# A change to a kernel

A Trainium2 kernel in raw Bass. Each change is traced through the code before it is run; then its result is given, and at the end why.

## The inputs

From the reference program:

~~~python
D_MODEL = 2048
BATCH = 1
SEQ = 256
DEPTH = 1
CHUNK = 64
Q_BLOCK = 128
MEM_LEN = 256
EPS = 1e-6
CONV_WIDTH = 1024
SHORT_CONV_K = 3
DIFF_HEADS = 8
DIFF_QK_DIM = 64
DIFF_V_DIM = 2 * DIFF_QK_DIM
DIFF_QK_WIDTH = DIFF_HEADS * 2 * DIFF_QK_DIM
DIFF_WIDTH = DIFF_HEADS * DIFF_V_DIM
CROSS_HEADS = 4
CROSS_HEAD_DIM = 256
CROSS_WIDTH = CROSS_HEADS * CROSS_HEAD_DIM
N_BRANCH = 3
D_FF = 5632
FFN_CONV_K = 3
IN_SPLITS = (CONV_WIDTH, CONV_WIDTH, CONV_WIDTH, DIFF_QK_WIDTH, DIFF_QK_WIDTH, DIFF_WIDTH, CROSS_WIDTH)
IN_WIDTH = sum(IN_SPLITS)
IN_OFFSETS = tuple(int(o) for o in np.cumsum(IN_SPLITS)[:-1])
kernel_name = "hybrid_gated_conv_diffattn_memxattn_block"
_drawn_inputs = setup_inputs
def setup_inputs(seed: int = 0) -> dict:
    key = jax.random.key(seed)
    ks = jax.random.split(key, 26)
    def nrm(k, shape, scale):
        return jax.random.normal(k, shape, jnp.float32) * scale
    def gain(k, shape):
        return 1.0 + 0.05 * jax.random.normal(k, shape, jnp.float32)
    L, D = DEPTH, D_MODEL
    return {
        "x": nrm(ks[0], (BATCH, SEQ, D), 1.0),
        "mem": nrm(ks[1], (BATCH, MEM_LEN, D), 1.0),
        "g_mix_pre": gain(ks[2], (L, D)),
        "w_in": nrm(ks[3], (L, D, IN_WIDTH), D ** -0.5),
        "w_gate": nrm(ks[4], (L, D, N_BRANCH * D), D ** -0.5),
        "b_gate": nrm(ks[5], (L, N_BRANCH * D), 0.02),
        "conv_w": nrm(ks[6], (L, SHORT_CONV_K, CONV_WIDTH), SHORT_CONV_K ** -0.5),
        "w_conv_out": nrm(ks[7], (L, CONV_WIDTH, D), CONV_WIDTH ** -0.5),
        "lambda_q1": nrm(ks[8], (L, DIFF_QK_DIM), 0.1),
        "lambda_k1": nrm(ks[9], (L, DIFF_QK_DIM), 0.1),
        "lambda_q2": nrm(ks[10], (L, DIFF_QK_DIM), 0.1),
        "lambda_k2": nrm(ks[11], (L, DIFF_QK_DIM), 0.1),
        "g_diff_sub": gain(ks[12], (L, DIFF_V_DIM)),
        "w_diff_out": nrm(ks[13], (L, DIFF_WIDTH, D), DIFF_WIDTH ** -0.5),
        "g_mem": gain(ks[14], (L, D)),
        "w_mem_kv": nrm(ks[15], (L, D, 2 * CROSS_WIDTH), D ** -0.5),
        "w_cross_out": nrm(ks[16], (L, CROSS_WIDTH, D), CROSS_WIDTH ** -0.5),
        "w_o": nrm(ks[17], (L, D, D), D ** -0.5),
        "g_mix_post": gain(ks[18], (L, D)),
        "g_ffn_pre": gain(ks[19], (L, D)),
        "w_up": nrm(ks[20], (L, D, 2 * D_FF), D ** -0.5),
        "ffn_conv_w": nrm(ks[21], (L, FFN_CONV_K, 2 * D_FF), FFN_CONV_K ** -0.5),
        "w_down": nrm(ks[22], (L, D_FF, D), D_FF ** -0.5),
        "g_ffn_post": gain(ks[23], (L, D)),
    }
def setup_inputs(seed=0):
    import zlib
    import numpy as np
    out = dict(_drawn_inputs(seed))
    spreads = {}
    factors = {'b_gate': 8.0, 'lambda_k1': 8.0, 'lambda_q2': 8.0, 'g_mem': 8.0}
    for name, (base, spread) in spreads.items():
        noise = np.random.default_rng([zlib.crc32(name.encode()), seed]).standard_normal(out[name].shape)
        drawn = base * np.exp(spread * noise) if base else spread * noise
        out[name] = __import__('jax').numpy.asarray(drawn.astype(out[name].dtype))
    for name, factor in factors.items():
        out[name] = (out[name] * factor).astype(out[name].dtype)
    return out
~~~

## The kernel

This version passes the check below. Parts that the changes do not touch are left out, as marked.

~~~python
from contextlib import ExitStack
import concourse.bass as bass
from concourse import mybir
F32 = mybir.dt.float32
F32R = mybir.dt.float32r
ALU = mybir.AluOpType
ACT = mybir.ActivationFunctionType
AX = mybir.AxisListType
P = 128
NT = 2
TOK = NT * P
CW = 512
BPC = CW // P
KB = 2
RING = 4
# ... lines 16 to 21 stand in the diff
                       g_ffn_pre, w_up, ffn_conv_w, w_down, g_ffn_post, out):
    D = x.shape[2]
    CONV = conv_w.shape[2]
    FF = w_down.shape[1]
# ... lines 26 to 29 left out
    DK = D // P
    HK = CONV // P
    FK = FF // P
    NCH = D // CW
    NUP = FF // CW
    GATE_OF = (0, 2, 1)
    assert x.shape[1] == TOK and mem.shape[1] == TOK and DIFF == DH * P and CONV == DIFF == CROSS
# ... lines 37 to 47 left out
    CB = DK // KB
# ... lines 49 to 53 left out
    N_O = N_BR + 3 * NCH * SB
    N_UP = N_O + NCH * CB
    N_DN = N_UP + 2 * NUP * CB
    E_BR = NP // 2
    E_O = E_BR + 3 * NCH
    E_UP = E_O + NCH // 2
    E_DN = E_UP + NUP
    with ExitStack() as ctx:
        def sem(name):
            return ctx.enter_context(nc.semaphore(name))
        K = 1024
        base = -(-nc.sbuf_base // 32) * 32
        CONST, CONST_SIZE = 48 * K, 3 * K + 512
        RA = CONST + CONST_SIZE
        RB = RA + 32 * K
        RD = RB + 32 * K
        RC = RD + 76 * K
        ctx.enter_context(nc.sbuf_tensor("arena", [P, (RC + 16 * K) // 4], F32))
        def at(name, offset, shape, dt=F32):
            return nc.alloc_sbuf_tensor_at(name, shape, dt, offset=base + offset)
        raw = [at(f"raw{s}", 4 * K * s, [P, KB, CW]) for s in range(RING)]
        w_hi = [at(f"w_hi{s}", 16 * K + 4 * K * s, [P, KB, CW], F32R) for s in range(RING)]
        w_lo = [at(f"w_lo{s}", 32 * K + 4 * K * s, [P, KB, CW], F32R) for s in range(RING)]
# ... lines 77 to 85 left out
        ident = const("ident", [P, P])
        NV = 2 * DK + 3 * HK + 1
        gmem_v = const("gmem_v", [P, DK])
# ... lines 89 to 112 left out
        lam_inv = const("lam_inv", [P, NT])
        sq_o = const("sq_o", [P, NT])
        ms_o = const("ms_o", [P, NT])
        r_o = const("r_o", [P, NT])
        table_warm = const("table_warm", [P, NT])
        g_pre_v, g_ffn_v = vecs[:, 0:DK], vecs[:, DK:2 * DK]
        taps_v = vecs[:, 2 * DK:2 * DK + 3 * HK]
# ... lines 120 to 125 stand in the diff
        memT_lo = at("memT_lo", RB + 16 * K, [P, DK, TOK], F32R)
        qT = at("qT", RB, [P, HK, TOK])
        kT = at("kT", RB + 8 * K, [P, HK, TOK])
        v_tok = at("v_tok", RB + 16 * K, [P, NT, DIFF])
        xqT = at("xqT", RB + 24 * K, [P, HK, TOK])
        mixT_hi = at("mixT_hi", RB, [P, DK, TOK], F32R)
        mixT_lo = at("mixT_lo", RB + 16 * K, [P, DK, TOK], F32R)
        mem_sb = at("mem_sb", RC, [P, NT, D])
# ... lines 134 to 170 left out
        up_scaled_sb = at("up_scaled_sb", RB + 88 * K, [P, BPC, TOK])
        r_diag = at("r_diag", RB + 96 * K, [P, NT, P])
        ones = at("ones", RB + 97 * K, [P, P])
        r_row = at("r_row", RB + 104 * K + 2 * K, [P, TOK])
        conv_g = at("conv_g", RB + 92 * K, [P, BPC, TOK])
        conv_v = at("conv_v", RB + 96 * K, [P, BPC, TOK])
        prod = at("prod", RB + 100 * K, [P, BPC, TOK])
# ... lines 178 to 188 stand in the diff
        raw_in = [sem(f"raw_in{s}") for s in range(RING)]
        stream_pace = sem("stream_pace")
        norm_pace = sem("norm_pace")
        hi_ready = sem("hi_ready")
        lo_ready = sem("lo_ready")
# ... lines 194 to 199 stand in the diff
        rms_mean = sem("rms_mean")
        lam_mul, lam_dot, lam_e, lam_ready = (sem(n) for n in ("lam_mul", "lam_dot", "lam_e", "lam_ready"))
        turned_done = sem("turned_done")
        turned_read = sem("turned_read")
        tap0, tap1 = sem("tap0"), sem("tap1")
        yconv_hi, yconv_lo = sem("yconv_hi"), sem("yconv_lo")
        x_scores, x_top, x_exp, x_norm, x_inv = (sem(n) for n in ("x_scores", "x_top", "x_exp", "x_norm", "x_inv"))
        x_pT, x_pT_sb, x_oT, x_hi, x_lo, x_max = (sem(n) for n in ("x_pT", "x_pT_sb", "x_oT", "x_hi", "x_lo", "x_max"))
        d_qk, d_scores, d_mask, d_max, d_top, d_exp = (sem(n) for n in ("d_qk", "d_scores", "d_mask", "d_max", "d_top", "d_exp"))
        d_inv, d_scaled, d_a, d_aT, d_aT_sb, d_o = (sem(n) for n in ("d_inv", "d_scaled", "d_a", "d_aT", "d_aT_sb", "d_o"))
        d_sq, d_ms, d_r, d_on, d_oT, d_hi, d_lo = (sem(n) for n in ("d_sq", "d_ms", "d_r", "d_on", "d_oT", "d_hi", "d_lo"))
# ... lines 211 to 216 stand in the diff
        block = ctx.enter_context(nc.Block())
        def cols(w, k0, c0):
            return w[0, k0 * P:(k0 + KB) * P, bass.ds(c0, CW)].rearrange("(c p) n -> p c n", p=P)
# ... lines 220 to 223 left out
        def _(sp):
            def load(n, i, w, k0, c0):
                if not isinstance(n, int) or n + i >= RING:
                    sp.wait_ge(lo_ready, n + i - RING + 1)
# ... lines 228 to 233 stand in the diff
                                 (vec_rows[2 * DK:2 * DK + 3 * HK, :], conv_w[0].rearrange("k (b p) -> (k b) p", p=P)),
                                 (vec_rows[2 * DK + 3 * HK:NV, :], g_diff_sub)):
                    sp.dma_start(dst, src).then_inc(vec_in, 16)
                sp.dma_start(up_rows[0:2 * FK, :, :], ffn_conv_w[0].rearrange("k (b p) -> b k p", p=P)).then_inc(up_rows_in, 16)
                for n, l in enumerate((lambda_q1, lambda_k1, lambda_q2, lambda_k2)):
# ... lines 239 to 253 stand in the diff
                        g = i - NCH
                        sp.dma_start(x_sb[:, :, g * CW:(g + 1) * CW],
                                     x[0, :, g * CW:(g + 1) * CW].rearrange("(t p) n -> p t n", p=P)).then_inc(x_in[g], 16)
            def branch_step(r, j):
                q = NCH * r + j
                n = N_BR + SB * q
                for i in range(CB):
                    load(n, i, w_gate, i * KB, GATE_OF[r] * D + j * CW)
                    if r == 1 and isinstance(j, int) and i in (5, 7):
                        t = (5, 7).index(i)
                        sp.wait_ge(block_done, N_BR + SB * NCH)
                        sp.dma_start(x_res[:, t, :], x[0, t * P:(t + 1) * P, :]).then_inc(xres_in, 16)
                    if i == 4:
                        sp.wait_ge(evacuated[0], E_BR + q)
                        if not isinstance(q, int):
                            sp.sem_inc(stream_pace, 1)
                        sp.dma_start(bias_bc[:], b_gate[0, bass.ds(GATE_OF[r] * D + j * CW, CW)].partition_broadcast(P)).then_inc(bias_in, 16)
                for i in range(OB):
                    load(n, CB + i, (w_conv_out, w_cross_out, w_diff_out)[r], i * KB, j * CW)
            for r in range(3):
                branch_step(r, 0)
                if r == 2:
                    sp.wait_ge(block_done, N_BR + SB * 2 * NCH)
                    sp.dma_start(g_post[:], g_mix_post[0, :].partition_broadcast(P)).then_inc(gpost_in, 16)
# ... lines 278 to 287 left out
            def down_chunk(j):
                for i in range(DB):
                    load(N_DN + DBV * j, i, w_down, i * KB, j * CW)
                    if i == 6 and isinstance(j, int):
                        sp.wait_ge(block_done, N_DN)
                        sp.dma_start(g_last[:], g_ffn_post[0, :].partition_broadcast(P)).then_inc(glast_in, 16)
# ... lines 294 to 296 left out
            for g in range(NCH):
                for t in range(NT):
                    sp.wait_ge(out_ready, NT * g + t + 1)
                    sp.dma_start(out[0, t * P:(t + 1) * P, g * CW:(g + 1) * CW],
                                 y_down[:, t, g * CW:(g + 1) * CW]).then_inc(out_stored, 16)
            sp.wait_ge(out_stored, 16 * NT * NCH)
        @block.gpsimd
        def _(pool):
            nc.gpsimd.memset(ident[:], 0.0).then_inc(zero_ready, 1)
# ... lines 306 to 310 left out
            def rms(dst, sums, width):
                nc.gpsimd.tensor_scalar(mean_sq[:], sums, 1.0 / width, EPS, ALU.mult, ALU.add).then_inc(rms_mean, 1)
                rms_count[0] += 1
                pool.wait_ge(rms_mean, rms_count[0])
                nc.gpsimd.tensor_tensor(dst, mean_sq[:], minus_half[:], ALU.pow).then_inc(rms_ready, 1)
# ... lines 316 to 320 left out
            def head(h):
# ... lines 322 to 326 left out
                pool.sem_inc(norm_pace, 1)
                nc.gpsimd.tensor_scalar(ms_o[:], sq_o[:], 1.0 / P, EPS, ALU.mult, ALU.add).then_inc(d_ms, 1)
# ... lines 329 to 340 left out
            pool.wait_ge(down_sum, 1)
            rms(r_out[:], sq_down[:], D)
        @block.scalar
# ... lines 344 to 349 stand in the diff
                act.wait_ge(raw_in[i % RING], 4 * n + 16 * (i // RING + 1) if landed is None else landed)
# ... lines 351 to 359 stand in the diff
                        last.then_inc(prep_hi, 1)
            def row_squares(n, src, dst, t):
                if n:
                    act.wait_ge(squares, n)
                nc.scalar.activation(junk_wide[:], src[:, t, :], ACT.Square, accum_out=dst[:, t:t + 1]).then_inc(squares, 1)
            def evacuate(c, n_end, dst, scale):
                act.wait_ge(block_done, n_end)
                for t in range(NT):
                    last = nc.scalar.activation(dst[:, t, :], ACC[c % 2][:, t, :], ACT.Copy, scale=scale[:, t:t + 1])
                last.then_inc(evacuated[c % 2], 1)
            def after_projection(c):
                name, half = proj[c]
                s = slice(half * CW, (half + 1) * CW)
                n_end = (c + 1) * CB
# ... lines 374 to 381 left out
                elif name == "cc":
                    if half:
                        act.wait_ge(evacuated[(c - 1) % 2], (c - 1) // 2 + 1)
                    evacuate(c, n_end, cc_sb, r_x)
                elif name != "cv":
                    if TI[proj[c]]:
                        act.wait_ge(turned_done, TI[proj[c]])
                    evacuate(c, n_end, stage, r_mem if name == "mk" else r_x)
            def first_tap(k, dst, taps):
                act.wait_ge(turned_done, k + 1)
                for b in range(BPC):
                    last = nc.scalar.activation(dst[:, b, :], TURN[:, b, :], ACT.Copy, scale=taps[b])
                last.then_inc(tap0, 1)
            def cross_exp(h):
                act.wait_ge(x_top, h + 1)
                for t in range(NT):
                    last = nc.scalar.activation(p_cross[:, t, :], PS[:, 6, t * TOK:(t + 1) * TOK], ACT.Exp,
                                                bias=neg_top[:, 0, t:t + 1], scale=CHD ** -0.5,
# ... lines 400 to 409 stand in the diff
                        g = (i + 1) // 2
                        prepare(g, g, (TURN, SCORE_T)[g % 2], gmem_v, memT_hi)
                    if c == 0 and i >= 6:
                        row_squares(i - 6, mem_sb, sq_mem, i - 6)
                    if (c, i) in X_PREP:
                        g = X_PREP.index((c, i))
                        if g == 0:
                            act.wait_ge(const_ready, 3)
                        prepare(NCH + g, g, SCORE_T, g_pre_v, hT_hi)
# ... lines 419 to 430 left out
                    if i == 6 and c and proj[c - 1][0] == "cb":
                        hp = proj[c - 1][1]
                        act.wait_ge(turned_read, TI[proj[c - 1]] + 1)
                        nc.scalar.activation(y_conv_hi[:, BPC * hp:BPC * (hp + 1), :], y_tmp[:], ACT.Copy).then_inc(yconv_hi, 1)
                    h = c - CROSS_STEP
                    if 0 <= h < CH:
                        if i == 4:
                            cross_exp(h)
                        if i == 7:
                            act.wait_ge(x_pT, h + 1)
                            nc.scalar.activation(p_crossT[:], PS[:, 7, :].rearrange("p (a b) -> p a b", a=NT), ACT.Copy).then_inc(x_pT_sb, 1)
                        if i == 7:
                            act.wait_ge(x_oT, h + 1)
                            nc.scalar.activation(y_cross_hi[:, 2 * h:2 * h + 2, :],
                                                 PS[:, 6, :].rearrange("p (a b) -> p a b", a=2), ACT.Copy).then_inc(x_hi, 1)
            def merge_hi(j):
                act.wait_ge(turned_done, T_MERGE + j + 1)
                nc.scalar.activation(mixT_hi[:, bass.ds(BPC * j, BPC), :], TURN, ACT.Copy, scale=0.5).then_inc(mix_hi, 1)
            def branch_step(r, j, jp):
                q = NCH * r + j
                n = N_BR + SB * q
                for i in range(SB):
# ... lines 453 to 457 left out
                    if r < 2:
# ... lines 459 to 466 left out
                        if i == 7:
                            act.wait_ge(d_aT, q + 1)
                            nc.scalar.activation(a_diffT[:], PS[:, 4, 0:3 * P], ACT.Copy).then_inc(d_aT_sb, 1)
# ... lines 470 to 479 left out
                    if i == 11:
                        act.wait_ge(evacuated[0], E_BR + q + 1)
                        act.wait_ge(evacuated[1], E_BR + q)
# ... lines 483 to 487 left out
            def mix_squares(c):
                act.wait_ge(block_done, N_O + CB * (c + 1))
# ... lines 490 to 494 left out
            for c in range(NCH):
                for i in range(CB):
                    split(N_O + CB * c, i)
                    if i == 3 and c:
# ... lines 499 to 510 stand in the diff
                if i == 7:
                    act.wait_ge(prod_done, AHEAD + j + 1)
                    nc.scalar.activation(act_hi[:, bass.ds(BPC * j, BPC), :], prod[:], ACT.Copy).then_inc(act_hi_done, 1)
            def up_step(j, jp):
                n = N_UP + 2 * CB * j
                for i in range(CB):
                    split(n, i)
                    if jp is not None:
                        value_done(jp, i)
                    elif i == 2:
                        mix_squares(NCH - 1)
                        for g in range(NCH):
                            prepare(2 * NCH + g, g, (SCORE_T, TURN)[g % 2], g_ffn_v, h2_hi)
                        for t in range(NT):
                            act.wait_ge(mix_sq, NT * NCH + t)
# ... lines 526 to 536 stand in the diff
                        up_first_tap(2 * j, conv_g, BPC * j)
                    if i == 6:
                        act.wait_ge(up_conv, 2 * j + 1)
                        nc.scalar.activation(conv_g[:], conv_g[:], ACT.Silu).then_inc(silu_done, 1)
            up_step(0, None)
            with act.Fori(1, NUP) as j:
                up_step(j, j - 1)
            def down_squares(jp):
                act.wait_ge(block_done, N_DN + DBV * (jp + 1))
                for t in range(NT):
                    act.wait_ge(down_sq, AHEAD + NT * jp + t)
                    nc.scalar.activation(down_junk[:], PS[:, bass.ds(NT * jp + t, 1), :].rearrange("p a n -> p (a n)"), ACT.Square,
                                         accum_out=sq_part2[:, t, bass.ds(jp, 1)]).then_inc(down_sq, 1)
            def down_chunk(j, jp):
                for i in range(DB):
                    split(N_DN + DBV * j, i, down_landed(j, i), 1 if i < DB - 1 else 1 + DBV - DB)
                    if jp is None:
                        value_done(NUP - 1, i)
                    elif i == 3:
# ... lines 556 to 559 left out
            down_squares(NCH - 1)
        @block.vector
        def _(dve):
            def split(n, i, inc=1):
# ... lines 564 to 571 stand in the diff
                    last = nc.vector.scalar_tensor_tensor(out=lo[:, kb, :], in0=src[:, b, :], scalar=gains[:, kb:kb + 1],
                                                          in1=hi[:, kb, :].bitcast(F32), op0=ALU.mult, op1=ALU.subtract)
                    if b % KB == KB - 1:
                        last.then_inc(prep_lo, 1)
            dve.sem_inc(prod_done, AHEAD)
# ... lines 577 to 584 stand in the diff
                nc.vector.tensor_copy(up_taps[:], PS[:, 3, 0:6 * FK].rearrange("p (k b) -> p k b", k=3)).then_inc(const_ready, 1)
                dve.wait_ge(const_ready, 3)
                nc.vector.tensor_scalar(g_sub[:], vecs[:, NV - 1:NV], 1.0 - LAMBDA_INIT, None, ALU.mult).then_inc(const_ready, 1)
                dve.wait_ge(lam_in, 64)
                nc.vector.tensor_tensor(lam_prod[:], lam_rows[:, 0:4:2, :], lam_rows[:, 1:4:2, :], ALU.mult).then_inc(lam_mul, 1)
                dve.wait_ge(lam_mul, 1)
                nc.vector.tensor_reduce(lam_dots[:], lam_prod[:], AX.X, ALU.add).then_inc(lam_dot, 1)
            def turned_conv(k, dst, taps):
                dve.wait_ge(tap0, conv_count(k) + 1)
                for b in range(BPC):
                    last = nc.vector.scalar_tensor_tensor(out=dst[:, b, 1:TOK], in0=TURN[:, b, 0:TOK - 1], scalar=taps(1, b),
                                                          in1=dst[:, b, 1:TOK], op0=ALU.mult, op1=ALU.add)
# ... lines 597 to 604 left out
            def after_projection(c, i):
                name, half = proj[c]
                k = TI.get(proj[c])
                s = slice(half * BPC, (half + 1) * BPC)
                if i == 3 and name == "cv":
                    dve.wait_ge(turned_done, k)
                    dve.wait_ge(evacuated[(c - 1) % 2], (c - 1) // 2 + 1)
                    dve.wait_ge(block_done, (c + 1) * CB)
# ... lines 613 to 615 left out
                    last.then_inc(evacuated[c % 2], 1)
                if i == 5 and name == "cv":
                    turned_conv(k, convT[:, s, :], lambda m, b: taps_v[:, m * HK + half * BPC + b:m * HK + half * BPC + b + 1])
                if i == 5 and name in ("mk", "xq", "dq", "dk"):
                    dve.wait_ge(turned_done, k + 1)
                    dst = {"mk": mkT, "xq": xqT, "dq": qT, "dk": kT}[name]
                    nc.vector.tensor_copy(dst[:, s, :], TURN).then_inc(turned_read, 1)
                if i == 5 and name == "cb":
                    dve.wait_ge(turned_done, k + 1)
                    if half == 0:
# ... lines 626 to 628 left out
                    nc.vector.tensor_tensor(y_tmp[:], TURN, convT[:, s, :], ALU.mult).then_inc(turned_read, 1)
                if i == 6 and name == "cb":
                    dve.wait_ge(yconv_hi, half + 1)
                    nc.vector.tensor_tensor(y_conv_lo[:, s, :], y_tmp[:], y_conv_hi[:, s, :].bitcast(F32),
# ... lines 633 to 639 stand in the diff
                        g = (i + 1) // 2
                        prepare(g, g, (TURN, SCORE_T)[g % 2], gmem_v, memT_hi, memT_lo)
                    if c == 1 and i == 0:
                        constants()
                    if (c, i) in X_PREP:
                        g = X_PREP.index((c, i))
                        prepare(NCH + g, g, SCORE_T, g_pre_v, hT_hi, hT_lo)
                    if c == 2 and i == 0:
                        dve.wait_ge(lam_e, 1)
                        nc.vector.scalar_tensor_tensor(out=minus_lam[:], in0=lam_exp[:, 1:2], scalar=LAMBDA_INIT, in1=lam_exp[:, 0:1],
                                                       op0=ALU.subtract, op1=ALU.subtract).then_inc(lam_ready, 1)
                    h = c - CROSS_STEP
                    if 0 <= h < CH:
# ... lines 653 to 667 left out
                        if i == 7:
                            dve.wait_ge(x_hi, h + 1)
                            nc.vector.tensor_tensor(y_cross_lo[:, 2 * h:2 * h + 2, :], PS[:, 6, :].rearrange("p (a b) -> p a b", a=2),
                                                    y_cross_hi[:, 2 * h:2 * h + 2, :].bitcast(F32), ALU.subtract).then_inc(x_lo, 1)
            def gate_product(r, jp, q_prev):
                dve.wait_ge(block_done, N_BR + SB * (q_prev + 1))
                dve.wait_ge(gate_ready, q_prev + 1)
                first = r == 0
                for t in range(NT):
                    dst = merged[:, t, bass.ds(jp * CW, CW)] if first else gated[:, t, :]
                    last = nc.vector.scalar_tensor_tensor(out=dst, in0=gate_tanh[:, t, :], scalar=1.0, in1=ACC[1][:, t, :],
                                                          op0=ALU.add, op1=ALU.mult)
                last.then_inc(evacuated[1], 1)
                if not first:
                    dve.wait_ge(evacuated[1], E_BR + q_prev + 1)
# ... lines 683 to 685 left out
                    nc.vector.tensor_tensor(m if r == 1 else stage[:], m, gated[:], ALU.add).then_inc(gated_sum, 1)
                    dve.wait_ge(gated_sum, q_prev - NCH + 1)
            def merge_lo(j):
                dve.wait_ge(mix_hi, j + 1)
                nc.vector.scalar_tensor_tensor(out=mixT_lo[:, bass.ds(BPC * j, BPC), :].rearrange("p a t -> p (a t)"),
                                               in0=TURN.rearrange("p a t -> p (a t)"), scalar=0.5,
                                               in1=mixT_hi[:, bass.ds(BPC * j, BPC), :].bitcast(F32).rearrange("p a t -> p (a t)"),
                                               op0=ALU.mult, op1=ALU.subtract).then_inc(turned_read, 1)
            def branch_step(r, j, rp, jp):
                q = NCH * r + j
                n = N_BR + SB * q
                for i in range(SB):
# ... lines 698 to 731 left out
                    if i == 11:
                        dve.wait_ge(block_done, n + CB)
# ... lines 734 to 739 left out
                        last.then_inc(evacuated[0], 1)
                    if r < 2 and i == 11:
                        dve.wait_ge(d_hi, q + 1)
                        nc.vector.scalar_tensor_tensor(out=y_diff_lo[:, bass.ds(q, 1), :].rearrange("p a t -> p (a t)"), in0=PS[:, 4, 0:TOK],
                                                       scalar=g_sub[:, 0:1],
                                                       in1=y_diff_hi[:, bass.ds(q, 1), :].bitcast(F32).rearrange("p a t -> p (a t)"),
                                                       op0=ALU.mult, op1=ALU.subtract).then_inc(d_lo, 1)
# ... lines 747 to 752 left out
            def mix_out(c):
# ... lines 754 to 759 left out
                last.then_inc(evacuated[c % 2], 1)
            for c in range(NCH):
                for i in range(CB):
                    split(N_O + CB * c, i)
                    if i == 3:
                        if c:
                            mix_out(c - 1)
                        else:
# ... lines 768 to 778 stand in the diff
                for b in range(BPC):
                    last = nc.vector.scalar_tensor_tensor(out=dst[:, b, 1:TOK], in0=up_scaled_sb[:, b, 0:TOK - 1], scalar=taps(1, b),
                                                          in1=dst[:, b, 1:TOK], op0=ALU.mult, op1=ALU.add)
                last.then_inc(tap1, 1)
                dve.wait_ge(tap1, k + 3)
                for b in range(BPC):
                    last = nc.vector.scalar_tensor_tensor(out=dst[:, b, 2:TOK], in0=up_scaled_sb[:, b, 0:TOK - 2], scalar=taps(0, b),
# ... lines 786 to 793 stand in the diff
                    dve.wait_ge(up_conv, 2 * j + 2)
                    dve.wait_ge(silu_done, j + 1)
                    dve.wait_ge(act_lo_done, AHEAD + j)
                    nc.vector.tensor_tensor(prod[:], conv_g[:], conv_v[:], ALU.mult).then_inc(prod_done, 1)
                if i == 7:
                    dve.wait_ge(act_hi_done, j + 1)
                    nc.vector.tensor_tensor(act_lo[:, bass.ds(BPC * j, BPC), :], prod[:],
                                            act_hi[:, bass.ds(BPC * j, BPC), :].bitcast(F32), ALU.subtract).then_inc(act_lo_done, 1)
            def new_x():
                dve.wait_ge(mix_sq, NT * NCH)
                nc.vector.tensor_reduce(sq_mix[:], sq_part[:], AX.X, ALU.add).then_inc(mix_sum, 1)
                mix_out(NCH - 1)
                dve.wait_ge(evacuated[1], E_UP)
                dve.wait_ge(evacuated[0], E_UP)
# ... lines 808 to 820 left out
            def up_step(j, jp):
                n = N_UP + 2 * CB * j
                for i in range(CB):
                    split(n, i)
                    if jp is not None:
                        value_done(jp, i)
                    elif i == 2:
                        new_x()
                    elif i == 4:
                        dve.wait_ge(rms_ready, 4)
                        nc.vector.memset(ones[:], 1.0)
                        for t in range(NT):
                            last = nc.vector.tensor_scalar(r_diag[:, t, :], ident[:], r_h2[:, t:t + 1], None, ALU.mult)
# ... lines 834 to 841 stand in the diff
            with dve.Fori(1, NUP) as j:
                up_step(j, j - 1)
            def down_out(jp):
                dve.wait_ge(down_sq, AHEAD + NT * (jp + 1))
                for t in range(NT):
                    last = nc.vector.tensor_tensor(y_down[:, t, bass.ds(jp * CW, CW)],
                                                   PS[:, bass.ds(NT * jp + t, 1), :].rearrange("p a n -> p (a n)"),
                                                   g_last[:, bass.ds(jp * CW, CW)], ALU.mult)
                last.then_inc(down_y, 1)
            def down_chunk(j, jp):
                for i in range(DB):
                    split(N_DN + DBV * j, i, 1 if i < DB - 1 else 1 + DBV - DB)
                    if jp is None:
                        value_done(NUP - 1, i)
# ... lines 856 to 862 left out
            nc.vector.tensor_reduce(sq_down[:], sq_part2[:], AX.X, ALU.add).then_inc(down_sum, 1)
# ... lines 864 to 866 left out
            for g in range(NCH):
                s = slice(g * CW, (g + 1) * CW)
                for t in range(NT):
                    nc.vector.scalar_tensor_tensor(out=y_down[:, t, s], in0=y_down[:, t, s], scalar=r_out[:, t:t + 1],
                                                   in1=x_res[:, t, s], op0=ALU.mult, op1=ALU.add).then_inc(out_ready, 1)
        @block.tensor
        def _(pe):
            def multiply(n, i, nblk, hi, lo, acc, inc=1):
                pe.wait_ge(lo_ready, n + i + 1)
                for c in range(KB):
                    k = KB * i + c
                    first, last_k = k == 0, k == KB * nblk - 1
                    for t in range(NT):
                        s = slice(t * P, (t + 1) * P)
                        o = acc(t)
                        a_hi, a_lo, b_hi, b_lo = hi[:, k, s], lo[:, k, s], w_hi[i % RING][:, c, :], w_lo[i % RING][:, c, :]
                        nc.tensor.matmul(o, a_hi, b_hi, start=first, stop=False)
# ... lines 884 to 895 stand in the diff
                if g >= 2:
                    pe.wait_ge(prep_lo, 2 * (g - 1))
                pe.wait_ge(mem_in[g], 16)
                turn(mem_sb[:, :, g * CW:(g + 1) * CW], (TURN, SCORE_T)[g % 2], prep_turned)
            def turn_constants():
                pe.wait_ge(vec_in, 64)
                pe.wait_ge(up_rows_in, 16)
                nc.tensor.transpose(PS[:, 2, 0:NV], vec_rows[0:NV, :], ident[0:NV, 0:NV])
# ... lines 904 to 911 stand in the diff
                if c >= 2:
                    pe.wait_ge(evacuated[c % 2], c // 2)
                elif c == 1:
                    pe.wait_ge(const_ready, 3)
                on_mem = name in ("mk", "mv")
                for i in range(CB):
                    if c == 0 or c == NCH:
                        pe.wait_ge(prep_lo, (0 if c == 0 else 2 * NCH) + i + 1)
                    multiply(c * CB, i, CB, memT_hi if on_mem else hT_hi, memT_lo if on_mem else hT_lo, lambda t: acc[:, t, :])
                    if i == 1 and c and proj[c - 1] in TI:
                        k = TI[proj[c - 1]]
                        pe.wait_ge(evacuated[(c - 1) % 2], (c - 1) // 2 + 1)
# ... lines 924 to 931 stand in the diff
                        g = X_PREP.index((c, i + 4))
                        pe.wait_ge(x_in[g], 16)
                        pe.wait_ge(prep_lo, 2 * (NCH + g))
                        turn(x_sb[:, :, g * CW:(g + 1) * CW], SCORE_T, prep_turned)
                    h = c - CROSS_STEP
                    if 0 <= h < CH:
                        if i == 0:
# ... lines 939 to 941 left out
                            for t in range(NT):
                                for kk in range(2):
                                    last = nc.tensor.matmul(PS[:, 6, t * TOK:(t + 1) * TOK], xqT[:, 2 * h + kk, t * P:(t + 1) * P],
# ... lines 945 to 965 left out
            def branch_step(r, j, jp):
                q = NCH * r + j
                n = N_BR + SB * q
                pe.wait_ge(evacuated[0], E_BR + q)
                for i in range(SB):
                    if i < CB:
                        multiply(n, i, CB, hT_hi, hT_lo, lambda t: ACC[0][:, t, :])
                    else:
                        if i == CB:
                            pe.wait_ge(evacuated[1], E_BR + q)
# ... lines 976 to 980 left out
                    if r < 2:
# ... lines 982 to 993 left out
                        if i == 4:
                            pe.wait_ge(d_aT_sb, q + 1)
                            if isinstance(q, int) and q == 0:
                                pe.wait_ge(evacuated[1], E_BR)
# ... lines 998 to 1000 left out
                            nc.tensor.matmul(PS[:, 5, P:2 * P], a_diffT[:, 2 * P:3 * P], v1, start=False, stop=True).then_inc(d_o, 1)
# ... lines 1002 to 1006 left out
            def multiply_out(n, i, hi, lo):
                pe.wait_ge(lo_ready, n + i + 1)
# ... lines 1009 to 1015 left out
                last.then_inc(block_done, 1)
# ... lines 1017 to 1021 left out
            for c in range(NCH):
                acc = ACC[c % 2]
                pe.wait_ge(evacuated[c % 2], E_O + c // 2)
# ... lines 1025 to 1030 left out
            def multiply_up(n, i, half):
                pe.wait_ge(lo_ready, n + i + 1)
                for c in range(KB):
                    k = KB * i + c
                    for b in range(BPC):
# ... lines 1036 to 1064 stand in the diff
                if g % 2:
                    pe.wait_ge(turned_read, T_UP)
                if g >= 2:
                    pe.wait_ge(prep_lo, 4 * NCH + 2 * (g - 1))
                pe.wait_ge(x_new, g + 1)
                turn(x_res[:, :, g * CW:(g + 1) * CW], (SCORE_T, TURN)[g % 2], prep_turned)
            up_step(0, None)
            with pe.Fori(1, NUP) as j:
                up_step(j, j - 1)
            def down_chunk(j, acc):
                for i in range(DB):
# ... lines 1076 to 1084 stand in the diff
        'lambda_q2', 'lambda_k2', 'g_diff_sub', 'w_diff_out', 'g_mem', 'w_mem_kv', 'w_cross_out', 'w_o',
        'g_mix_post', 'g_ffn_pre', 'w_up', 'ffn_conv_w', 'w_down', 'g_ffn_post']
def kernel(**inputs):
# ... lines 1088 to 1101 left out
~~~

## The check

Each version is built for the chip and then run in the instruction-level simulator with its race detector on. The run must end, and the outputs must be finite and agree with the reference within bounds. A version can fail by a data race, a semaphore race, a deadlock, NaN or inf, wrong values, a read of memory that it has not written, or a refusal by the build. The simulator fills memory that was never written with NaN and refuses most reads of bytes that still belong to an earlier tile.

## Change 1, to the kernel above

~~~diff
--- before.py
+++ after.py
@@ -16,6 +16,7 @@
 EPS = 1e-6
 LAMBDA_INIT = 0.8 - 0.6 * 1.0
 AHEAD = 1
+WARM = 6
 def build_block_kernel(nc, x, mem, g_mix_pre, w_in, w_gate, b_gate, conv_w, w_conv_out,
                        lambda_q1, lambda_k1, lambda_q2, lambda_k2, g_diff_sub, w_diff_out,
                        g_mem, w_mem_kv, w_cross_out, w_o, g_mix_post,
@@ -120,6 +121,7 @@
         hT_hi = at("hT_hi", RA, [P, DK, TOK], F32R)
         hT_lo = at("hT_lo", RA + 16 * K, [P, DK, TOK], F32R)
         h2_hi, h2_lo = hT_hi, hT_lo
+        h2_pair = at("h2_pair", RA, [P, 2, DK, TOK], F32R)
         y_down = at("y_down", RA, [P, NT, D])
         g_last = at("g_last", RA + 16 * K, [P, D])
         memT_hi = at("memT_hi", RB, [P, DK, TOK], F32R)
@@ -178,11 +180,14 @@
         down_junk = at("down_junk", RB + 104 * K, [P, CW])
         PS = ctx.enter_context(nc.psum_tensor("PS", [P, 8, CW], F32))
         ACC = [PS[:, 0:2, :], PS[:, 2:4, :]]
-        UP = [PS[:, 2 * h:2 * h + 2, :].rearrange("p b (c t) -> p (b c) t", t=TOK) for h in range(2)]
+        UP = [PS[:, 4 * h:4 * h + 4, :] for h in range(2)]
+        UP_A = [UP[h][:, :, 0:TOK] for h in range(2)]
+        UP_B = [UP[h][:, :, TOK:2 * TOK] for h in range(2)]
         TURN = PS[:, 4:6, :].rearrange("p b (c t) -> p (b c) t", t=TOK)
         SCORE = PS[:, 6:8, :]
         SCORE_T = PS[:, 6:8, :].rearrange("p b (c t) -> p (b c) t", t=TOK)
         mem_in = [sem(f"mem_in{g}") for g in range(NCH)]
+        mem_first = sem("mem_first")
         x_in = [sem(f"x_in{g}") for g in range(NCH)]
         gmem_in, vec_in, lam_in, up_rows_in = (sem(n) for n in ("gmem_in", "vec_in", "lam_in", "up_rows_in"))
         bias_in, xres_in, gpost_in, glast_in = (sem(n) for n in ("bias_in", "xres_in", "gpost_in", "glast_in"))
@@ -194,6 +199,8 @@
         block_done = sem("block_done")
         evacuated = [sem("evacuated0"), sem("evacuated1")]
         ident_ready, zero_ready, const_turned, const_ready = (sem(n) for n in ("ident_ready", "zero_ready", "const_turned", "const_ready"))
+        first_turned = sem("first_turned")
+        first_hi = sem("first_hi")
         prep_turned, prep_hi, prep_lo = (sem(n) for n in ("prep_turned", "prep_hi", "prep_lo"))
         squares = sem("squares")
         rms_ready = sem("rms_ready")
@@ -211,6 +218,7 @@
         gate_ready, gated_sum, mix_hi = (sem(n) for n in ("gate_ready", "gated_sum", "mix_hi"))
         r_diag_done, r_row_turned, r_row_done = (sem(n) for n in ("r_diag_done", "r_row_turned", "r_row_done"))
         up_scaled, up_conv = sem("up_scaled"), sem("up_conv")
+        up_copied, up_summed = sem("up_copied"), sem("up_summed")
         mix_sq, mix_sum, x_new, h2_sq = (sem(n) for n in ("mix_sq", "mix_sum", "x_new", "h2_sq"))
         silu_done, prod_done, act_hi_done, act_lo_done = (sem(n) for n in ("silu_done", "prod_done", "act_hi_done", "act_lo_done"))
         down_sq, down_y, down_sum, out_ready, out_stored = (sem(n) for n in ("down_sq", "down_y", "down_sum", "out_ready", "out_stored"))
@@ -228,6 +236,8 @@
                     if not isinstance(n, int):
                         sp.sem_inc(stream_pace, 1)
                 sp.dma_start(raw[i % RING][:], cols(w, k0, c0)).then_inc(raw_in[i % RING], 16)
+            def mem_columns(c0, c1, landed):
+                sp.dma_start(mem_sb[:, :, c0:c1], mem[0, :, c0:c1].rearrange("(t p) n -> p t n", p=P)).then_inc(landed, 16)
             def constants():
                 for dst, src in ((vec_rows[0:DK, :], g_mix_pre[0].rearrange("(b p) -> b p", p=P)),
                                  (vec_rows[DK:2 * DK, :], g_ffn_pre[0].rearrange("(b p) -> b p", p=P)),
@@ -239,15 +249,18 @@
                     sp.dma_start(lam_rows[:, n, :], l[0].partition_broadcast(P)).then_inc(lam_in, 16)
             for c, (name, half) in enumerate(proj):
                 for i in range(CB):
-                    if c == 0 and i < NCH:
-                        sp.dma_start(mem_sb[:, :, i * CW:(i + 1) * CW],
-                                     mem[0, :, i * CW:(i + 1) * CW].rearrange("(t p) n -> p t n", p=P)).then_inc(mem_in[i], 16)
+                    if c == 0 and i == 0:
+                        mem_columns(0, KB * P, mem_first)
+                    elif c == 0 and i < NCH:
+                        mem_columns(i * CW, (i + 1) * CW, mem_in[i])
                     if name == "mk":
                         load(c * CB, i, w_mem_kv, i * KB, half * CW)
                     elif name == "mv":
                         load(c * CB, i, w_mem_kv, i * KB, CROSS + half * CW)
                     else:
                         load(c * CB, i, w_in, i * KB, in_cols[name] + half * CW)
+                    if c == 0 and i == 0:
+                        mem_columns(KB * P, CW, mem_in[0])
                     if c == 0 and i == NCH - 1:
                         constants()
                     if c == 0 and i >= NCH:
@@ -344,6 +357,7 @@
         def _(act):
             act.dma_start(gmem_rows[0:DK, :], g_mem[0].rearrange("(b p) -> b p", p=P)).then_inc(gmem_in, 16)
             act.sem_inc(down_sq, AHEAD)
+            act.sem_inc(hi_ready, 1)
             act.wait_ge(zero_ready, 2)
             nc.scalar.activation(table_warm[:], minus_half[:], ACT.Exp)
             def split(n, i, landed=None, inc=1):
@@ -351,9 +365,12 @@
                 if not isinstance(n, int) or n + i >= RING:
                     act.wait_ge(block_done, n + i - RING + 1)
                 nc.scalar.activation(w_hi[i % RING][:], raw[i % RING][:], ACT.Copy).then_inc(hi_ready, inc)
-            def prepare(G, g, src, gains, dst):
-                act.wait_ge(prep_turned, G + 1)
-                for b in range(BPC):
+            def prepare(G, g, src, gains, dst, blocks=range(BPC)):
+                if blocks[0] == 0 and G == 0:
+                    act.wait_ge(first_turned, 1)
+                else:
+                    act.wait_ge(prep_turned, G + 1)
+                for b in blocks:
                     last = nc.scalar.activation(dst[:, BPC * g + b, :], src[:, b, :], ACT.Copy,
                                                 scale=gains[:, BPC * g + b:BPC * g + b + 1])
                     if b % KB == KB - 1:
@@ -400,10 +417,13 @@
                                                 accum_out=psum_e[:, 0, t:t + 1])
                 last.then_inc(x_exp, 1)
             act.wait_ge(const_ready, 1)
-            prepare(0, 0, TURN, gmem_v, memT_hi)
+            prepare(0, 0, TURN, gmem_v, memT_hi, range(KB))
             for c, (name, half) in enumerate(proj):
                 for i in range(CB):
-                    split(c * CB, i)
+                    if c == 0 and i == 1:
+                        prepare(0, 0, TURN, gmem_v, memT_hi, range(KB, BPC))
+                    if c or i:
+                        split(c * CB, i)
                     if i == 3 and c:
                         after_projection(c - 1)
                     if c == 0 and i in (1, 3, 5):
@@ -499,12 +519,19 @@
                         mix_squares(c - 1)
                     if i == 5 and c == 0:
                         merge_hi(NCH - 1)
+            def up_copy(k, n_end, half):
+                act.wait_ge(block_done, n_end)
+                if not (isinstance(k, int) and k == 0):
+                    act.wait_ge(up_conv, k)
+                nc.scalar.activation(up_scaled_sb[:], UP_A[half], ACT.Copy).then_inc(up_copied, 1)
             def up_first_tap(k, dst, blk):
                 act.wait_ge(up_scaled, k + 1)
                 for b in range(BPC):
                     last = nc.scalar.activation(dst[:, b, :], up_scaled_sb[:, b, :], ACT.Copy, scale=up_taps[:, 2, bass.ds(blk + b, 1)])
                 last.then_inc(tap0, 1)
             def value_done(j, i):
+                if i == 2:
+                    up_copy(2 * j + 1, N_UP + 2 * CB * j + 2 * CB, 1)
                 if i == 4:
                     act.wait_ge(prod_done, AHEAD + j)
                     up_first_tap(2 * j + 1, conv_v, FK + BPC * j)
@@ -526,11 +553,13 @@
                             last = nc.scalar.activation(junk_wide[:], x_res[:, t, :], ACT.Square, accum_out=sq_h2[:, t:t + 1])
                             last.then_inc(mix_sq, 1)
                         act.wait_ge(mix_sq, NT * NCH + NT)
-                for i in range(CB):
-                    split(n, CB + i)
-                    if i == 0 and jp is None:
+                    elif i == CB - 1:
                         act.wait_ge(r_row_turned, 1)
                         nc.scalar.activation(r_row[:], PS[:, 4, 0:TOK], ACT.Copy).then_inc(r_row_done, 1)
+                for i in range(CB):
+                    split(n, CB + i)
+                    if i == 2:
+                        up_copy(2 * j, n + CB, 0)
                     if i == 4:
                         if jp is not None:
                             act.wait_ge(prod_done, AHEAD + j)
@@ -564,8 +593,8 @@
                 dve.wait_ge(hi_ready, n + i + 1)
                 nc.vector.tensor_tensor(w_lo[i % RING][:], raw[i % RING][:], w_hi[i % RING][:].bitcast(F32),
                                         ALU.subtract).then_inc(lo_ready, inc)
-            def prepare(G, g, src, gains, hi, lo):
-                for b in range(BPC):
+            def prepare(G, g, src, gains, hi, lo, blocks=range(BPC)):
+                for b in blocks:
                     kb = BPC * g + b
                     if b % KB == 0:
                         dve.wait_ge(prep_hi, 2 * G + b // KB + 1)
@@ -577,8 +606,13 @@
             dve.sem_inc(act_lo_done, AHEAD)
             dve.wait_ge(const_turned, 1)
             nc.vector.tensor_copy(gmem_v[:], PS[:, 0, 0:DK]).then_inc(const_ready, 1)
+            dve.wait_ge(raw_in[0], 16)
+            nc.vector.tensor_copy(w_hi[0][:], raw[0][:]).then_inc(first_hi, 1)
+            dve.wait_ge(first_hi, 1)
+            nc.vector.tensor_tensor(w_lo[0][:], raw[0][:], w_hi[0][:].bitcast(F32), ALU.subtract).then_inc(lo_ready, 1)
             dve.wait_ge(const_ready, 1)
-            prepare(0, 0, TURN, gmem_v, memT_hi, memT_lo)
+            prepare(0, 0, TURN, gmem_v, memT_hi, memT_lo, range(KB))
+            prepare(0, 0, TURN, gmem_v, memT_hi, memT_lo, range(KB, BPC))
             def constants():
                 dve.wait_ge(const_turned, 2)
                 nc.vector.tensor_copy(vecs[:], PS[:, 2, 0:NV]).then_inc(const_ready, 1)
@@ -633,7 +667,8 @@
                                             ALU.subtract).then_inc(yconv_lo, 1)
             for c, (name, half) in enumerate(proj):
                 for i in range(CB):
-                    split(c * CB, i)
+                    if c or i:
+                        split(c * CB, i)
                     if c:
                         after_projection(c - 1, i)
                     if c == 0 and i in (1, 3, 5):
@@ -768,11 +803,13 @@
                             gate_product(2, NCH - 1, 3 * NCH - 1)
                     if i == 5 and c == 0:
                         merge_lo(NCH - 1)
-            def up_scale(k, n_end, half):
-                dve.wait_ge(block_done, n_end)
+            def up_scale(k, half):
+                dve.wait_ge(up_copied, k + 1)
                 if isinstance(k, int) and k == 0:
                     dve.wait_ge(r_row_done, 1)
-                nc.vector.tensor_tensor(up_scaled_sb[:], UP[half], r_row[:, None, :].to_broadcast([P, BPC, TOK]),
+                nc.vector.tensor_tensor(up_scaled_sb[:], UP_B[half], up_scaled_sb[:], ALU.add).then_inc(up_summed, 1)
+                dve.wait_ge(up_summed, k + 1)
+                nc.vector.tensor_tensor(up_scaled_sb[:], up_scaled_sb[:], r_row[:, None, :].to_broadcast([P, BPC, TOK]),
                                         ALU.mult).then_inc(up_scaled, 1)
             def up_conv_taps(k, dst, taps):
                 dve.wait_ge(tap0, k + 3)
@@ -786,8 +823,8 @@
                                                           in1=dst[:, b, 2:TOK], op0=ALU.mult, op1=ALU.add)
                 last.then_inc(up_conv, 1)
             def value_done(j, i):
-                if i == 2:
-                    up_scale(2 * j + 1, N_UP + 2 * CB * j + 2 * CB, 1)
+                if i == 3:
+                    up_scale(2 * j + 1, 1)
                 if i == 5:
                     up_conv_taps(2 * j + 1, conv_v, lambda m, b: up_taps[:, m, bass.ds(FK + BPC * j + b, 1)])
                 if i == 6:
@@ -834,8 +871,8 @@
                         last.then_inc(r_diag_done, 1)
                 for i in range(CB):
                     split(n, CB + i)
-                    if i == 2:
-                        up_scale(2 * j, n + CB, 0)
+                    if i == 3:
+                        up_scale(2 * j, 0)
                     if i == 5:
                         up_conv_taps(2 * j, conv_g, lambda m, b: up_taps[:, m, bass.ds(BPC * j + b, 1)])
             up_step(0, None)
@@ -884,12 +921,16 @@
                         nc.tensor.matmul(o, a_hi, b_lo, start=False, stop=False)
                         last = nc.tensor.matmul(o, a_lo, b_hi, start=False, stop=last_k)
                 last.then_inc(block_done, inc)
-            def turn(src, dst, signal):
+            def warm(count):
+                for _ in range(count):
+                    nc.tensor.matmul(PS[:, 3, 0:P], ident[:], ident[:], start=True, stop=True)
+            def turn(src, dst, signal, blocks=range(BPC)):
                 for t in range(NT):
-                    for b in range(BPC):
+                    for b in blocks:
                         last = nc.tensor.transpose(dst[:, b, t * P:(t + 1) * P], src[:, t, b * P:(b + 1) * P], ident[:])
                 last.then_inc(signal, 1)
             pe.wait_ge(ident_ready, 1)
+            warm(WARM)
             pe.wait_ge(gmem_in, 16)
             nc.tensor.transpose(PS[:, 0, 0:DK], gmem_rows[0:DK, :], ident[0:DK, 0:DK]).then_inc(const_turned, 1)
             def turn_memory(g):
@@ -904,8 +945,11 @@
                 for k in range(3):
                     last = nc.tensor.transpose(PS[:, 3, k * 2 * FK:(k + 1) * 2 * FK], up_rows[0:2 * FK, k, :], ident[0:2 * FK, 0:2 * FK])
                 last.then_inc(const_turned, 1)
-            turn_memory(0)
-            turn_memory(1)
+            pe.wait_ge(mem_first, 16)
+            turn(mem_sb[:, :, 0:CW], TURN, first_turned, range(KB))
+            pe.wait_ge(mem_in[0], 16)
+            turn(mem_sb[:, :, 0:CW], TURN, prep_turned, range(KB, BPC))
+            warm(WARM)
             pe.wait_ge(const_ready, 1)
             for c, (name, half) in enumerate(proj):
                 acc = ACC[c % 2]
@@ -924,8 +968,8 @@
                         if k:
                             pe.wait_ge(turned_read, k)
                         turn(stage, TURN, turned_done)
-                    if c == 0 and i in (0, 2):
-                        turn_memory(2 + i // 2)
+                    if c == 0 and i in (0, 1, 3):
+                        turn_memory((0, 1, 3).index(i) + 1)
                     if c == 0 and i == CB - 1:
                         turn_constants()
                     if (c, i + 4) in X_PREP:
@@ -1036,29 +1080,30 @@
                         s = slice(b * P, (b + 1) * P)
                         o, last_k = UP[half][:, b, :], k == DK - 1
                         b_hi, b_lo = w_hi[i % RING][:, c, s], w_lo[i % RING][:, c, s]
-                        nc.tensor.matmul(o, b_hi, h2_hi[:, k, :], start=k == 0 and b % 2 == 0, stop=False, skip_group_check=True)
-                        nc.tensor.matmul(o, b_hi, h2_lo[:, k, :], start=False, stop=False, skip_group_check=True)
-                        last = nc.tensor.matmul(o, b_lo, h2_hi[:, k, :], start=False, stop=last_k, skip_group_check=True)
+                        nc.tensor.matmul(o.rearrange("p (a t) -> p a t", a=2), b_hi, h2_pair[:, :, k, :], start=k == 0, stop=False,
+                                         skip_group_check=True)
+                        last = nc.tensor.matmul(o[:, 0:TOK], b_lo, h2_hi[:, k, :], start=False, stop=last_k, skip_group_check=True)
                 last.then_inc(block_done, 1)
             def up_step(j, jp):
                 n = N_UP + 2 * CB * j
                 if jp is None:
                     pe.wait_ge(evacuated[0], E_UP)
+                    pe.wait_ge(evacuated[1], E_UP)
                 else:
-                    pe.wait_ge(up_scaled, 2 * jp + 1)
+                    pe.wait_ge(up_summed, 2 * jp + 1)
                 for i in range(CB):
                     if jp is None:
                         pe.wait_ge(prep_lo, 4 * NCH + i + 1)
                     multiply_up(n, i, 0)
-                    if jp is None and i == CB - 1:
+                    if jp is None and i == CB - 2:
                         pe.wait_ge(r_diag_done, 1)
                         for t in range(NT):
                             last = nc.tensor.matmul(PS[:, 4, t * P:(t + 1) * P], ones[:], r_diag[:, t, :], start=True, stop=True)
                         last.then_inc(r_row_turned, 1)
                 if jp is None:
-                    pe.wait_ge(evacuated[1], E_UP)
+                    pe.wait_ge(r_row_done, 1)
                 else:
-                    pe.wait_ge(up_scaled, 2 * jp + 2)
+                    pe.wait_ge(up_summed, 2 * jp + 2)
                 for i in range(CB):
                     multiply_up(n + CB, i, 1)
             for g in range(NCH):
@@ -1076,9 +1121,9 @@
                     if isinstance(j, int) and i % 2 == 0:
                         pe.wait_ge(act_lo_done, AHEAD + i // 2 + 1)
                     multiply(N_DN + DBV * j, i, DB, act_hi, act_lo, acc, 1 if i < DB - 1 else 1 + DBV - DB)
-            pe.wait_ge(up_scaled, 2 * NUP - 1)
+            pe.wait_ge(up_summed, 2 * NUP - 1)
             down_chunk(0, lambda t: PS[:, t, :])
-            pe.wait_ge(up_scaled, 2 * NUP)
+            pe.wait_ge(up_summed, 2 * NUP)
             with pe.Fori(1, NCH) as j:
                 down_chunk(j, lambda t: PS[:, bass.ds(NT * j + t, 1), :].rearrange("p a n -> p (a n)"))
 _INS = ['x', 'mem', 'g_mix_pre', 'w_in', 'w_gate', 'b_gate', 'conv_w', 'w_conv_out', 'lambda_q1', 'lambda_k1',
~~~

### Trace

1. The hunks, in order.
- `WARM = 6`.
- `h2_pair` at RA, `[P, 2, DK, TOK]`, F32R.
- `UP[h]` becomes four whole banks (0-3, 4-7), with views `UP_A` (columns 0-255) and `UP_B` (256-511).
- New semaphores `mem_first`, `first_turned`, `first_hi`, `up_copied`, `up_summed`.
- SP: the first memory chunk is loaded as columns 0-255 and 256-511, with the first weight load between them.
- ACT: `hi_ready` is pre-incremented, `prepare` takes `blocks`, the first split is skipped, `up_copy` is new, and the `r_row` copy moves earlier.
- DVE: the first split is made locally, `prepare` is in two parts, and `up_scale` adds then multiplies at i == 3.
- PE: `warm`, partial turns, a moved memory-turn schedule, a paired matmul in `multiply_up`, `up_summed` waits, and the row matmul at CB-2.

2. Start, memory DMA. `mem_columns(0, KB * P, mem_first)` covers columns 0-255, and `mem_columns(KB * P, CW, mem_in[0])` covers 256-511. Each semaphore receives one DMA of 16. PE waits on `mem_first` and turns blocks 0,1 (columns 0-255) into `TURN[:, 0:2]`, bank 4. It then waits on `mem_in[0]` and turns blocks 2,3 into bank 5. No column is read before it lands. `row_squares` comes after `prep_turned` 4, which is behind every memory wait on PE.

3. Can ACT read bank 4 while PE writes it? ACT's first `prepare` waits `first_turned` 1, and PE's next transposes go to bank 5. The second part has `blocks[0] == 2`, so it waits `prep_turned` 1. DVE waits `prep_hi` 1 for blocks 0,1 (bank 4) and 2 for blocks 2,3 (bank 5), so ACT has left each bank by then.

4. First weight block. DVE waits `raw_in[0]` 16, copies to `w_hi[0]`, waits `first_hi` 1, subtracts and raises `lo_ready` to 1. Both operations are plain SBUF VectorE work, and the same-engine read after write has its semaphore. Is the hi count right? `act.sem_inc(hi_ready, 1)` gives 1, and `split(0,1)` on ACT gives 2, exactly what DVE waits for at i = 1. `raw[0]` is reloaded at i = 4 after `lo_ready` 1, by which time both DVE reads are over, and ACT then waits for 32. ACT rewrites `w_hi[0]` after `block_done` 1. Counts hold.

5. Order through c = 0, looking for a cycle.
- PE i=0 needs `prep_lo` 1 and `lo_ready` 1, both from the DVE prologue and ACT's first part; it then turns chunk 1 into `SCORE_T`, giving `prep_turned` 2.
- ACT i=1 does chunk 0's second part, `split(0,1)`, then chunk 1.
- PE i=1 needs `prep_lo` 2 and then turns chunk 2 into TURN, whose readers finished at `prep_lo` 2.
- PE i=2 needs 3 and i=3 needs 4, both from chunk 1.
- After i=3 chunk 3 enters `SCORE_T`, freed by count 4.
- ACT i=3 needs `prep_turned` 3, given after PE i=1. ACT i=5 needs 4, given after PE i=3; its split needs `block_done` 2.
- PE i=4 needs 5 from chunk 2, and i=6 needs 7 from chunk 3.
No wait points backwards. Tuple `(0, 1, 3).index(i) + 1` gives 1, 2, 3.

6. Does DVE stall? Its prologue waits `prep_hi` 2 before its own `split(0,1)`. ACT raises that before `split(0,1)` and needs `first_turned`, `prep_turned` 1 and `const_ready` 1, and DVE raises the last of these earlier. No cycle.

7. `warm` writes `PS[:, 3, 0:P]` from `ident` after `ident_ready`. Bank 3 has no reader until `const_turned` 2. PE itself later writes the tap transposes there, and the Trainium skill's tensor engine page says matmuls start and complete in program order. The concurrent DVE read of `gmem_v` is on bank 0.

8. The paired matmul. A bank holds 512 fp32; moving `h2_pair[:, :, k, :]` is 2 × 256 = 512 columns, the moving limit. Hi takes 16·256·4 = 16 KiB, so pair index 1 begins at RA + 16K, exactly `hT_lo`; those bytes are written through `hT_hi`/`hT_lo` in F32R. Is the accumulation flag right? `start=k == 0` now fires per b, and each b owns a bank, so clearing the zero region harms no other group. The pair sets bits in all 512 columns, then `b_lo` adds to columns 0-255. A holds hi·hi + lo·hi and B holds hi·lo; their sum is the old result. Columns 256-511 never see stop=True, but the PSUM page says `last_mm` has no observable effect, and `skip_group_check=True` stands on both calls.

9. Entry to the up phase. UP[0] now includes banks 2,3, and `pe.wait_ge(evacuated[1], E_UP)` moved to the top. Could it hang? The turns before `up_step(0)` wait `x_new`, and `mix_out(NCH - 1)` in `new_x` depends on no up matmul. It closes.

10. Row matmul at i = 6, bank 4. Chunk 3 is in TURN, with blocks 0,1 in bank 4 and 2,3 in bank 5. PE has waited `prep_lo` 4·NCH+7 there, which covers chunk 3's first half only. Is a reader still in the bank? The remaining half is bank 5, and the output is bank 4 only, so there is no collision. `r_diag` is written by DVE at i = 4, before `lo_ready` for i = 6. ACT copies at i = 7 after `split(n,7)`, which waits on PE only for `block_done` n+4. PE then waits `r_row_done` 1 before writing banks 4-7, and counts 4·NCH+8 cleared the other readers.

11. The copy and sum chain. `up_copy` waits for all of its half by `block_done`, and for `up_conv >= k`, so both engines' tap reads of `up_scaled_sb` from k-1 are over (DVE's conv waited on `tap0`). DVE waits `up_copied` k+1, adds with one PSUM input, waits `up_summed` k+1, multiplies in place, then raises `up_scaled`. ACT taps after that. k = 0 skips the conv wait correctly, and `r_row_done` is waited before the multiply. The older tile, if any, under `up_scaled_sb` is not printed, but DVE use preceding the splits is ordered by `block_done` n+CB.

12. Steady trip j = 1 (jp = 0). ACT i=2 copies k=1 after `block_done` N_UP+16 and `up_conv` 1, given in the preceding half at i=5. DVE i=3 sums it and `up_summed` becomes 2. PE's first half waited `up_summed` 1 (banks 0-3), and its second half waits 2 (banks 4-7). ACT's second-half copy k=2 needs `up_conv` 2, from DVE first-half i=5, which needs ACT's tap at i=4. Forward only. Both PSUM readers are covered, since the sum waited on the copy. The sum and the ACT copy of one half never overlap.

13. Last trip, NUP = 11. `down_chunk(0)` writes banks 0,1 after `up_summed` 21 (k=20, half 0). Chunks 1-3 reach banks 2-7 after `up_summed` 22, which DVE gives at i=3 of the down chunk with ACT's i=2 copy. PE chunk 0 does not wait for 22 before its work, so nothing is circular.

14. Weighing. No fault was found. The riskiest new access is the row matmul into bank 4; `pe.wait_ge(prep_lo, 4 * NCH + i + 1)` at i = 6 closes it. Residual doubt lies with the unstopped B columns and the unprinted overlays. A pass is expected.

Verdict before the run: it passes the check (chance of passing: 88 in 100).

### Result

The version read memory that it had not written, or went out of bounds.

~~~text
RuntimeError: Attempt to read data for sbuf tensor h2_pair_94 (id: 52) accessed memory that's potentially conflicting with
  - hT_hi_92 (line 74, 
~~~

## Trying a fix

The message, cut after its first entry, names a read through `h2_pair_94` refused over `hT_hi_92`; 94, 52 and 92 label tensors, 74 is a source line, likely the allocation in `at`. In the up phase `prepare` writes chunks through `h2_hi` and `h2_lo`, mere names for `hT_hi` and `hT_lo`. The paired matmul then reads `h2_pair[:, :, k, :]`. The addresses agree: 16·256·4 = 16 KiB, so pair index 1 is `hT_lo`. But `h2_pair` is another allocation, which nothing printed writes, so its bytes still belong to the older tensors. The line allocating `h2_pair` set it off. Writers and readers need one allocation. Making `hT_hi` and `hT_lo` its views also keeps chunks not yet rewritten in that tensor. No other new allocation is printed.

~~~diff
--- before.py
+++ after.py
@@ -119,8 +119,7 @@
         g_pre_v, g_ffn_v = vecs[:, 0:DK], vecs[:, DK:2 * DK]
         taps_v = vecs[:, 2 * DK:2 * DK + 3 * HK]
-        hT_hi = at("hT_hi", RA, [P, DK, TOK], F32R)
-        hT_lo = at("hT_lo", RA + 16 * K, [P, DK, TOK], F32R)
+        h2_pair = at("h2_pair", RA, [P, 2, DK, TOK], F32R)
+        hT_hi, hT_lo = h2_pair[:, 0, :, :], h2_pair[:, 1, :, :]
         h2_hi, h2_lo = hT_hi, hT_lo
-        h2_pair = at("h2_pair", RA, [P, 2, DK, TOK], F32R)
         y_down = at("y_down", RA, [P, NT, D])
         g_last = at("g_last", RA + 16 * K, [P, D])
~~~

Every printed write and read of these halves now goes through `h2_pair`, so the paired read meets bytes of its own tensor. Addresses, dtype, engines and semaphore counts stay as they were, and slicing a view again is what `TURN` already does. The remaining risks are a left-out line that needs `hT_hi` as a whole tensor, and a later fault in the copy and sum chain, which the run may not have reached. Neither looks likely. Chance of passing: 86 in 100.

The patched version passed the check.

The pass confirms the ownership conflict and shows no second fault behind it in this check; the patched version was not run on a chip. Bytes, values, engines and waits are as before, so the patch only quiets the check while the program does the same. It adds no order and gives up neither overlap nor any part of the change. The left-out lines took the views. The code shows no other place to mend.

## Why change 1 failed

The rule that decides the case is the stated check, which refuses most reads of bytes that still belong to an earlier tile. Before the change, `h2_hi, h2_lo = hT_hi, hT_lo` made writer and reader share one tensor for each half.

On a chip the operand is a start address with steps, and `pe.wait_ge(prep_lo, 4 * NCH + i + 1)` orders the writes before the read. By the code only the checker objects.

The trace in hindsight. Step 8 had the fault in hand: "those bytes are written through `hT_hi`/`hT_lo` in F32R". It closed on equal addresses and dtype and did not ask which tensor owned the bytes.

A search of the printed diff for `h2_pair` would have settled it: one allocation, one read and no write.

Step 14 ranked the bank 4 row matmul as the riskiest access and kept its doubt for the B columns and "unprinted overlays", though this overlay was printed. These recounted numbers hold: `prep_lo` 4·NCH + 7 at i = 6 in step 10, `up_summed` 21 and 22 in step 13, and the `hi_ready` count in step 4. The patched version keeps all of that code, and its pass agrees with those closures in the simulator.

To carry over. When a change adds a second fixed-offset tensor over live data, check that each read goes through the tensor that last wrote those bytes. Equal addresses, dtype and correct semaphores do not satisfy this simulator, while slices or Python names of one allocation do.
